# A change to a kernel

A Trainium2 kernel in raw Bass. Each change is traced through the code before it is run; then its result is given, and at the end why.

## The inputs

From the reference program:

~~~python
D_MODEL = 2048
BATCH = 1
SEQ = 256
DEPTH = 1
DEC_BATCH = 8
DEC_SEQ = 4
PAST_LEN = 1024
PAGE_SIZE = 128
HEAD_DIM = 128
A_GROUPS = ((128, 1), (512, 4), (2048, 16))
A_HPG = 2
A_HEADS = A_HPG * len(A_GROUPS)
A_QBLK = 128
B_HEADS = 4
B_BLOCK = 256
B_TOPK = 3
B_QBLK = 128
C_CHUNK = 128
C_GROUPS = 4
C_GROUP_DIM = 128
C_WIDTH = C_GROUPS * C_GROUP_DIM
D_WINDOWS = (2, 4, 8, 16)
D_GROUP_DIM = 128
D_WIDTH = len(D_WINDOWS) * D_GROUP_DIM
D_STATE = max(D_WINDOWS) - 1
D_FF = 5632
CONV_W = 3
REL_BUCKETS = 32
REL_MAX_EXACT = 16
REL_MAX_DIST = 2048
N_BIAS_HEADS = A_HEADS + B_HEADS
N_BRANCH = 4
EPS = 1e-6
NEG = -1e30
A_W = A_HEADS * HEAD_DIM
A_OUT = A_HPG * HEAD_DIM
B_W = B_HEADS * HEAD_DIM
OFF_AQ = 0
OFF_AK = OFF_AQ + A_W
OFF_AV = OFF_AK + A_W
OFF_BQ = OFF_AV + A_W
OFF_BK = OFF_BQ + B_W
OFF_BV = OFF_BK + B_W
OFF_C = OFF_BV + B_W
OFF_D = OFF_C + 2 * C_WIDTH
OFF_G = OFF_D + D_WIDTH
N_IN = OFF_G + N_BRANCH * D_MODEL
~~~

The reference program's inputs, by name, type and shape:

~~~text
x_prompt: float32 [1, 256, 2048]
x_sample: float32 [8, 4, 2048]
cache_win0: float32 [1, 8, 128, 2, 2, 128]
cache_win1: float32 [1, 8, 512, 2, 2, 128]
cache_win2: float32 [1, 8, 1024, 2, 2, 128]
cache_k: float32 [1, 80, 128, 4, 128]
cache_v: float32 [1, 80, 128, 4, 128]
page_table: int32 [8, 8]
state_pool: float32 [1, 8, 15, 512]
state_conv: float32 [1, 8, 2, 11264]
rel_bias_table: float32 [32, 10]
norm_mix_pre: float32 [1, 2048]
w_in: float32 [1, 2048, 13568]
c_ln_g: float32 [1, 512]
c_ws: float32 [1, 4, 128, 128]
c_bs: float32 [1, 4, 128]
d_w: float32 [1, 4, 128, 128]
d_scale: float32 [1, 512]
p_a: float32 [1, 256, 2048]
p_b: float32 [1, 512, 2048]
p_c: float32 [1, 512, 2048]
p_d: float32 [1, 512, 2048]
w_o: float32 [1, 2048, 2048]
norm_mix_post: float32 [1, 2048]
norm_ffn_pre: float32 [1, 2048]
w_up: float32 [1, 2048, 11264]
conv_w: float32 [1, 3, 11264]
conv_b: float32 [1, 11264]
w_down: float32 [1, 5632, 2048]
norm_ffn_post: float32 [1, 2048]
~~~

## The kernel

This version passes the check below. Parts that the changes do not touch are left out, as marked.

~~~python
from contextlib import ExitStack
import numpy as np
import concourse.bass as bass
from concourse import mybir
F32 = mybir.dt.float32
F32R = mybir.dt.float32r
I32 = mybir.dt.int32
ALU = mybir.AluOpType
ACT = mybir.ActivationFunctionType
AX = mybir.AxisListType
P = 128
D_MODEL, KC = 2048, 16
NP_TOK, NB, NT = 256, 8, 4
NS = NB * NT
# ... lines 15 to 17 left out
A_HEADS, B_HEADS, HPG = 6, 4, 2
N_HEADS = A_HEADS + B_HEADS
PAST, PAGE, NPG = 1024, 128, 8
WIN_LEN = (128, 512, 1024)
BLOCK_KEYS, N_BLOCKS = 256, 4
D_WIN = (2, 4, 8, 16)
# ... lines 24 to 36 left out
N_RAW, N_SPLIT = 4, 2
# ... lines 38 to 45 left out
class Count:
    def __init__(self, sem, known, key):
        self.sem, self.known, self.key = sem, known, key
        self.n, self.round = 0, None
    def step(self, name, by=1):
        self.n += by
        self.known[self.key, name] = (self.n, self.round)
        return by
    def begin(self, loop):
        self.start, self.round = self.n, loop
    def end(self, rounds):
        self.known[self.key, "per", self.round] = self.n - self.start
        self.n = self.start + rounds * (self.n - self.start)
        self.round = None
    def at(self, name, i=None, back=0):
        n, loop = self.known.get((self.key, name), (1, None))
        if loop is None:
            return n
        per = self.known.get((self.key, "per", loop), 0)
        n -= back * per
        assert n >= 0, (self.key, name)
        return n if i is None else i * per + n
def constants():
# ... lines 69 to 81 left out
    win0 = onehot(131 - i, i >= 3)
# ... lines 83 to 90 left out
    sample = np.concatenate([past, win0, win1, win2, own_causal.reshape(33, -1), own_self.reshape(33, -1)], 1)
    count = np.minimum(np.arange(16) + 1, np.array(D_WIN)[:, None])
# ... lines 93 to 102 left out
def build(nc, known, d, o, ctx):
    def sem(name):
        return ctx.enter_context(nc.semaphore(name))
# ... lines 106 to 108 left out
    R_Z = R_XN + 2 * KC * CH
    R_RAW = R_Z + 49152
    R_SPLIT = R_RAW + N_RAW * 8192
    R_M = R_SPLIT + 2 * N_SPLIT * 8192
    R_VTOK = R_M + N_O * CH
# ... lines 114 to 123 left out
        at = small[0]
# ... lines 125 to 157 left out
    QA = 176
    qpad_a = sb("qpad_a", [P, NB, QA], F32, R_VTOK + 13600)
    kv = [sb(f"kv{s}", [P, 4, 512], F32, R_Z + 8192 * s) for s in range(6)]
    bias_b = sb("bias_b", [16, PAST + NB * NS], F32, R_SPLIT)
    bias_a = sb("bias_a", [8, 320 + NB * 96], F32, R_SPLIT + 5120)
    kt_b = sb("kt_b", [P, 2, 512], F32, R_SPLIT + 9472)
    kt_a = sb("kt_a", [P, 4, 512], F32, R_SPLIT + 13568)
    L_b = sb("L_b", [16, PAST + NS], F32, R_SPLIT + 21760)
    L_a = sb("L_a", [8, 416], F32, R_SPLIT + 25984)
    pt_b = sb("pt_b", [P, 9, 16], F32, R_SPLIT + 27648)
    pt_a = sb("pt_a", [P, 8 + 32 + 32 + 24], F32, R_SPLIT + 28224)
    ob = sb("ob", [16, 512], F32, R_SPLIT + 28608)
    oa = sb("oa", [8, 256], F32, R_SPLIT + 30656)
# ... lines 171 to 191 left out
    ident = keep("ident", [P, P])
# ... lines 193 to 197 left out
    qpad_b = keep("qpad_b", [P, NB, 64])
    v_own = keep("v_own", [NS, 1280])
# ... lines 200 to 203 left out
    pages = keep("pages", [1, NB * NPG], I32)
# ... lines 205 to 211 left out
    col = keep("col", [P, 16])
    win0 = keep("win0", [P, 512])
    qs_b = keep("qs_b", [P, 64])
    qs_a = keep("qs_a", [P, QA])
# ... lines 216 to 219 left out
    NORM = {"mix_pre": 0, "mix_post": 16, "ffn_pre": 32, "ffn_post": 48, "c_ln": 64, "d_scale": 68}
    ps = nc.alloc_psum_tensor("ps", [P, 8, 512], F32)
    u_dram = nc.dram_tensor("u_dram", [N_HEADS, P, 384], F32)
    x_dram = nc.dram_tensor("x_dram", [P, KC, TOK], F32)
    def view(t, n_part, off, dims):
        a = t[:]
        return bass.AP(a.tensor, a.offset + off, [[a.ap[0][0], n_part]] + dims)
    pe = Count(sem("pe_done"), known, "pe")
    act = Count(sem("act_done"), known, "act")
    dve = Count(sem("dve_done"), known, "dve")
    pool = Count(sem("pool_done"), known, "pool")
    landed = {k: sem(f"landed_{k}") for k in
              ["prow", "nrow", "tab", "oh_prompt", "x", "u", "x_saved", "hist", "ws", "dw", "small", "pages",
               "oh_sample", "x_back", "crow", "win0"]}
    u_stored = [sem(f"u_stored{s}") for s in range(4)]
    w_landed = [sem(f"w_landed{s}") for s in range(N_RAW)]
    kv_landed = [sem(f"kv_landed{s}") for s in range(6)]
    stored = sem("stored")
# ... lines 238 to 243 stand in the diff
    m_copied = sem("m_copied")
    y_added = sem("y_added")
# ... lines 246 to 253 left out
    for slot in range(HPG):
# ... lines 255 to 257 left out
    for h in range(B_HEADS):
# ... lines 259 to 261 left out
    def unit_no(u0, per, i, j):
        if isinstance(i, int):
            return u0 + per * i + j, (u0 + per * i + j) // N_RAW, j % N_RAW, j % N_SPLIT
        return i * per + (u0 + j), i * (per // N_RAW) + (u0 + j) // N_RAW, j % N_RAW, j % N_SPLIT
    def ffn_unit(i, j):
# ... lines 267 to 272 stand in the diff
        sp.dma_start(x_nat[0:NS, 2, :], d["x_sample"].rearrange("n t c -> (n t) c")).then_inc(landed["x"], 16)
        def load(no, src):
            u, _, slot, _ = no
            if not isinstance(u, int) or u >= N_RAW:
                need = u - (N_RAW - 1)
                if not isinstance(need, int):
                    need = sp.snap(sp.to_reg(need))
                    sp.wait_ge(landed["x"], 32)
                sp.wait_ge(lo_ready, need)
# ... lines 282 to 295 left out
        sp.dma_start(U[:, :, :], bass.AP(u_dram.ap().tensor, P - 1, [[383, P], [P * 384, N_HEADS], [1, 256]]))\
            .then_inc(landed["u"], 16)
# ... lines 298 to 321 left out
        for g in range(3):
            L = WIN_LEN[g] + (NT if g == 2 else 0)
            dst = o[9 + g][0]
            for kv_i, src in ((0, k_tok[0:NS, 2, 256 * g:256 * g + 256]), (1, v_own[:, 256 * g:256 * g + 256])):
# ... lines 326 to 328 left out
        store(o[13][0].rearrange("n t h e -> (n t) (h e)"), v_own[:, 768:1280])
# ... lines 330 to 337 left out
        sp.wait_ge(dve.sem, dve.at(("P", NU - 1)))
        sp.wait_ge(pool.sem, pool.at("z_own"))
# ... lines 340 to 346 stand in the diff
                                         max_val=cache.shape[0] - 1)
# ... lines 348 to 369 stand in the diff
                    load(unit_no(U_MIX, 20, i, 5 * b + j),
                         rows(w_in, j * 512, SEG, i * UNIT_COLS + (OFF_G + b * D_MODEL)))
                load(unit_no(U_MIX, 20, i, 5 * b + 4), rows(d["p_" + "abcd"[b]][0], 0, P_CHUNKS[b], i * UNIT_COLS))
        with sp.Fori(0, 2) as i:
# ... lines 374 to 380 left out
        def down(i):
            for j in range(4):
                load(ffn_unit(i, 8 + j if not (isinstance(i, int) and i == 11) else j),
# ... lines 384 to 387 left out
        with sp.Fori(2, 11) as i:
# ... lines 389 to 409 left out
    def _(e):
        e.memset(ident[:, :], 0.0).then_inc(pool.sem, pool.step("ident0"))
        e.memset(ones[:, :], 1.0).then_inc(pool.sem, pool.step("ones"))
        e.wait_ge(pool.sem, pool.at("ident0"))
        e.affine_select(out=ident[:, :], in_=ident[:, :], compare_op=ALU.not_equal, fill=1.0, base=0,
                        pattern=[[-1, P]], channel_multiplier=1).then_inc(pool.sem, pool.step("ident"))
        e.wait_ge(pool.sem, pool.at("ident"))
# ... lines 417 to 444 left out
        e.wait_ge(landed["oh_sample"], 16)
        e.memset(qpad_b[:, :, :], 0.0).then_inc(pool.sem, pool.step("qb0"))
        e.memset(qpad_a[:, :, :], 0.0).then_inc(pool.sem, pool.step("qa0"))
        e.memset(pt_a[:, :], 0.0).then_inc(pool.sem, pool.step("pt_a0"))
        e.wait_ge(pool.sem, pool.at("qa0"))
        for h in range(B_HEADS):
            e.tensor_copy(view(qpad_b, P, 20 * h, [[64, NB], [1, NT]]),
                          z_own[:, Q_B + h, :].rearrange("p (n t) -> p n t", t=NT))\
                .then_inc(pool.sem, pool.step(("qb", h)))
        for g in range(3):
            for h in range(HPG):
                src = z_own[:, Q_A + 2 * g + h, :].rearrange("p (n t) -> p n t", t=NT)
                e.tensor_copy(view(qpad_a, P, 16 * g + 12 * h, [[QA, NB], [1, NT]]), src)\
                    .then_inc(pool.sem, pool.step(("qa", g, h)))
                if g:
# ... lines 460 to 472 stand in the diff
            e.memset(H[s][:, :, 0:2], 0.0).then_inc(pool.sem, pool.step(("H0", s)))
        with e.Fori(0, 11) as i:
# ... lines 475 to 488 left out
    def _(e):
        for name, dst, src in (
# ... lines 491 to 506 left out
            e.dma_start(dst, src).then_inc(landed[name], 16)
        def hi(no, k=SEG, n=UNIT_COLS):
# ... lines 509 to 512 left out
            e.activation(w_hi[s][:, 0:k, 0:n], w_raw[slot][:, 0:k, 0:n], ACT.Copy).then_inc(hi_ready, 1)
# ... lines 514 to 524 left out
        for c in range(1, KC, 2):
            e.wait_ge(pe.sem, pe.at(("xT", c)))
            e.activation(x_T[:, c, :], ps[:, 5, 0:TOK], ACT.Copy).then_inc(act.sem, act.step(("x_T", c)))
        e.wait_ge(dve.sem, dve.at(("x_T", KC - 2)))
        e.wait_ge(act.sem, act.at(("x_T", KC - 1)))
        e.dma_start(x_dram.ap(), x_T[:, :, :]).then_inc(landed["x_saved"], 16)
# ... lines 531 to 548 left out
        def z_out(g, side, n, done):
            e.wait_ge(unit_done, done)
            e.activation(Z[:, bass.ds(g * 4, n), :], ps[:, 4 * side:4 * side + n, 0:TOK], ACT.Copy).then_inc(z_copied, 1)
# ... lines 552 to 568 left out
        e.dma_start(ws_nat[:, :, :], d["c_ws"][0].rearrange("g t s -> t g s")).then_inc(landed["ws"], 16)
        e.wait_ge(lo_ready, U_MIX)
        e.dma_start(dw[:, :, :], d["d_w"][0].rearrange("g c e -> c g e")).then_inc(landed["dw"], 16)
        e.wait_ge(landed["u"], 16)
        e.dma_start(hist_rows[:, :], d["state_pool"][0].rearrange("n j c -> (n j) c")).then_inc(landed["hist"], 16)
# ... lines 574 to 588 left out
        e.activation(xd_rows[0:HIST, 0, :], ps[0:HIST, 7, :], ACT.Copy).then_inc(act.sem, act.step("xd_prompt"))
        e.activation(xd_rows[:, 1, :], ps[0:NS, 3, :], ACT.Copy).then_inc(act.sem, act.step("xd_own"))
        e.wait_ge(landed["x_saved"], 16)
        for c in range(4):
            e.wait_ge(pe.sem, pe.at(("dy", c)))
            e.activation(O[:, 10 + c, :], ps[:, (1, 2, 6, 7)[c], 0:TOK], ACT.Identity,
                         scale=gains[:, NORM["d_scale"] + c:NORM["d_scale"] + c + 1])\
                .then_inc(act.sem, act.step(("od", c)))
        def prompt_out(k):
            groups, oc, m = units[k]
            e.wait_ge(pe.sem, pe.at(("PV", k)))
            e.activation(O[:, oc, m * P:m * P + P], ps[:, 3 * (k % 2), 384:512], ACT.Copy)\
                .then_inc(act.sem, act.step(("O", k)))
        for k, (groups, oc, m) in enumerate(units):
            n = len(groups) * (m + 1) * P
            e.wait_ge(dve.sem, dve.at(("nm", k)))
            e.activation(Lp[:, k % 2, 0:n], Lp[:, k % 2, 0:n], ACT.Exp, bias=col[:, k % 2:k % 2 + 1],
                         accum_out=col[:, 2 + k % 2:3 + k % 2]).then_inc(act.sem, act.step(("E", k)))
            if k:
                prompt_out(k - 1)
            e.wait_ge(pe.sem, pe.at(("PT", k)))
# ... lines 610 to 642 stand in the diff
            e.activation(O_hi[:, 7 * h:7 * h + 7, :], O[:, 7 * h:7 * h + 7, :], ACT.Copy)\
                .then_inc(act.sem, act.step(("O_hi", h)))
        with e.Fori(0, 4) as i:
            for b in range(4):
# ... lines 647 to 654 left out
                first = NT if g < 2 else 0
                e.dma_start(o[9 + g][0, bass.ds(i * 2 + n0, nb), 0:WIN_LEN[g] - first],
                            d[f"cache_win{g}"][0, bass.ds(i * 2 + n0, nb), first:WIN_LEN[g]]).then_inc(copied, 16)
                hi(unit_no(U_MIX, 20, i, 5 * b + 6))
            e.wait_ge(merged_f, i + 1)
            e.activation(M_hi[:, bass.ds(i * 4, 4), :], acc[:, :, :], ACT.Copy).then_inc(merged_hi, 1)
        e.wait_ge(merged_lo, 4)
        e.dma_start(x1[:, :, :], x_dram.ap()).then_inc(landed["x_back"], 16)
        for c in range(8):
            rows_in = d["state_conv"][0].rearrange("n t c -> (n t) c")
            e.dma_start(crow[16 * c:16 * c + 16, :, :],
                        bass.AP(rows_in.tensor, rows_in.offset + c * P, [[2 * D_FF, 16], [8 * P, 11], [1, P]]))\
                .then_inc(landed["crow"], 16)
# ... lines 668 to 681 left out
        def h_out(i, s, done):
# ... lines 683 to 687 left out
            e.activation(H[s][:, :, 2:HS], src[:, :, 0:NP_TOK], ACT.Copy).then_inc(h_copied, 1)
            e.activation(view(H[s], P, HS + 2, [[HW, 4], [NT + 2, NB], [1, NT]]),
                         view(ps, P, 2048 * s + NP_TOK, [[512, 4], [NT, NB], [1, NT]]), ACT.Copy).then_inc(h_copied, 1)
        def act_high(i):
            e.wait_ge(act_f, i)
            e.activation(act_hi[:, :, 0:NP_TOK], hc[0][:, :, 0:NP_TOK], ACT.Copy).then_inc(act_hi_ready, 1)
            e.activation(view(act_hi, P, NP_TOK, [[TOK, 4], [NT, NB], [1, NT]]),
                         view(hc[0], P, HS, [[HW, 4], [NT + 2, NB], [1, NT]]), ACT.Copy).then_inc(act_hi_ready, 1)
# ... lines 696 to 742 left out
    def _(e):
# ... lines 744 to 805 left out
        e.scalar_tensor_tensor(out=vn[:, :, :], in0=view(ps, P, 6 * 512, [[0, 4], [1, TOK]]), scalar=-1.0 / 512,
                               in1=Z[:, V_C:X_D, :], op0=ALU.mult, op1=ALU.add).then_inc(dve.sem, dve.step("xc"))
        e.wait_ge(landed["x_saved"], 16)
# ... lines 809 to 822 left out
        e.reciprocal(stat[:, 2, :], stat[:, 1, :]).then_inc(dve.sem, dve.step("c_rstd"))
        e.wait_ge(dve.sem, dve.at("c_rstd"))
        for c in range(4):
            g = NORM["c_ln"] + c
            e.scalar_tensor_tensor(out=vn[:, c, :], in0=vn[:, c, :], scalar=gains[:, g:g + 1], in1=stat[:, 2, :],
                                   op0=ALU.mult, op1=ALU.mult).then_inc(dve.sem, dve.step(("vn", c)))
# ... lines 829 to 840 left out
        for m in range(3):
            e.wait_ge(pe.sem, pe.at(("mix", m)))
            t0, n = m * P, P if m < 2 else NS
            e.tensor_tensor(O[:, 6:10, t0:t0 + n], view(ps, P, (3 + m) * 512, [[n, 4], [1, n]]),
                            Z[:, U_C:V_C, t0:t0 + n], ALU.mult).then_inc(dve.sem, dve.step(("oc", m)))
        e.wait_ge(pool.sem, pool.at("s16"))
        sums = [xe_b, xe_a, xe_b, xe_a]
        for c in range(4):
            e.tensor_tensor(sums[c][:, c, HIST:HIST + 15], sums[c][:, c, HIST:HIST + 15],
                            ramp[:, 16 * c:16 * c + 15], ALU.mult).then_inc(dve.sem, dve.step(("ramp", c)))
        e.wait_ge(dve.sem, dve.at(("ramp", 3)))
        for c in range(4):
# ... lines 853 to 855 left out
            e.scalar_tensor_tensor(out=view(pooled, P, c * TOK + NP_TOK, [[NT, NB], [1, NT]]),
# ... lines 857 to 859 left out
                                   op0=ALU.mult, op1=ALU.subtract).then_inc(dve.sem, dve.step(("pooled", c)))
        def logits(k):
# ... lines 862 to 864 left out
            e.wait_ge(pe.sem, pe.at(("S", k)))
            if k >= 2:
                e.wait_ge(pe.sem, pe.at(("PT", k - 2)))
            e.scalar_tensor_tensor(out=view(Lp, P, 768 * (k % 2), [[nk, ng], [1, nk]]),
                                   in0=view(ps, P, 1536 * (k % 2), [[512, ng], [1, nk]]), scalar=SCALE,
                                   in1=view(U, P, h0 * 256 + 256 - nk, [[512, ng], [1, nk]]),
                                   op0=ALU.mult, op1=ALU.add).then_inc(dve.sem, dve.step(("L", k)))
# ... lines 872 to 874 left out
        def normalise(k):
# ... lines 876 to 881 left out
            e.tensor_scalar(Lp[:, k % 2, 0:n], Lp[:, k % 2, 0:n], col[:, 4 + k % 2:5 + k % 2], None, ALU.mult)\
                .then_inc(dve.sem, dve.step(("P", k)))
        e.wait_ge(landed["u"], 16)
# ... lines 885 to 896 left out
                          view(ps, 8, (3 * 512, 4 * 512, 4 * 512 + 256)[g], [[NS, NB], [1, NS]]))\
                .then_inc(dve.sem, dve.step(("bias_own", g)))
# ... lines 899 to 928 stand in the diff
            then(e.tensor_reduce(col[0:16, 11:12], col[0:16, 12:16], AX.X, ALU.max), "last")
            then(e.tensor_scalar(col[0:16, 12:16], col[0:16, 12:16], col[0:16, 11:12], NEG,
# ... lines 931 to 962 stand in the diff
            e.wait_ge(act.sem, act.at(("O_hi", h)))
            e.tensor_tensor(O_lo[:, 7 * h:7 * h + 7, :], O[:, 7 * h:7 * h + 7, :],
                            O_hi[:, 7 * h:7 * h + 7, :].bitcast(F32), ALU.subtract)\
                .then_inc(dve.sem, dve.step(("O_lo", h)))
        with e.Fori(0, 4) as i:
            def merge(b):
# ... lines 969 to 973 left out
                e.tensor_tensor(dst[:, :, :], ps[:, 4:8, 0:TOK], sig[:, :, :], ALU.mult).then_inc(p_used, 1)
                if b:
# ... lines 976 to 978 left out
                    e.tensor_tensor(acc[:, :, :], acc[:, :, :], tmp[:, :, :], ALU.add)\
# ... lines 980 to 1000 left out
        e.wait_ge(landed["x_back"], 16)
# ... lines 1002 to 1011 left out
        def conv_pair(i, s, k):
# ... lines 1013 to 1016 left out
            for tap in range(3):
                for c in (k, k + 1):
# ... lines 1019 to 1021 left out
                    if tap == 0:
                        e.tensor_scalar(dst, src, w[0], w[3], ALU.mult, ALU.add).then_inc(conv_step, 1)
# ... lines 1024 to 1040 left out
        def y_add(i, j, no):
            e.wait_ge(unit_done, no[0] + 1)
            e.wait_ge(y_added, i * 4 + (j - 0))
            e.tensor_tensor(m_T[:, 4 * j:4 * j + 4, :], ps[:, 4 * (j % 2):4 * (j % 2) + 4, 0:TOK],
                            m_T[:, 4 * j:4 * j + 4, :], ALU.add).then_inc(y_added, 1)
# ... lines 1046 to 1107 left out
    def _(e):
        def turn(dst, src, n):
            return e.transpose(dst, src, ident[0:n, 0:n])
# ... lines 1111 to 1116 left out
        def unit(no, x_hi, x_lo, k0, side, first, last, k=SEG, n=4):
# ... lines 1118 to 1128 left out
        e.wait_ge(pool.sem, pool.at("ident"))
# ... lines 1130 to 1192 left out
        e.wait_ge(landed["ws"], 16)
# ... lines 1194 to 1202 left out
        e.wait_ge(landed["hist"], 16)
# ... lines 1204 to 1214 left out
        e.wait_ge(landed["small"], 16 * 5)
# ... lines 1216 to 1219 left out
        for m in range(3):
# ... lines 1221 to 1224 left out
            bias = view(bs, 1, 0, [[1, 512]]) if m < 2 else view(bs_own, 1, 0, [[1, 128]])
# ... lines 1226 to 1231 left out
        e.wait_ge(landed["dw"], 16)
# ... lines 1233 to 1243 left out
            mm.then_inc(pe.sem, pe.step(("S", k)))
# ... lines 1245 to 1247 left out
        for k, (groups, oc, m) in enumerate(units):
            if k + 1 < NU:
                logits(k + 1)
            blocks = [(g, b) for g in range(len(groups)) for b in range(m + 1)]
            e.wait_ge(dve.sem, dve.at(("P", k)))
# ... lines 1253 to 1258 left out
            for n, (g, b) in enumerate(blocks):
                v = groups[g][2]
                mm = e.matmul(ps[:, 3 * (k % 2), 384:512], v_tok[:, b, v * P:v * P + P],
                              PTp[:, k % 2, n * P:n * P + P], start=n == 0, stop=n == len(blocks) - 1)
            mm.then_inc(pe.sem, pe.step(("PV", k)))
        e.wait_ge(landed["oh_sample"], 16)
        e.wait_ge(act.sem, act.at(("O", NU - 1)))
        def head_rows(h0, nh, t=None):
            return view(tab_t, 33, t * 40 + h0 * 4, [[1, 4 * nh]]) if t is not None \
# ... lines 1268 to 1278 left out
        biased(ps[0:8, 3, 0:256], 0, 2, S_CAUSAL, 256, 256)
        biased(ps[0:8, 4, 0:256], 2, 2, S_SELF, 256, 256)
# ... lines 1281 to 1386 stand in the diff
                         start=False, stop=False)
            for r in range(4):
                e.matmul(ps[0:8, 6, 0:256], pt_a[0:64, 40 + 8 * r:48 + 8 * r], kv[3][0:64, r, 256:512],
                         start=False, stop=False)
# ... lines 1391 to 1410 stand in the diff
                for j in range(4):
                    unit(unit_no(U_MIX, 20, i, 5 * b + j), xn_hi, xn_lo, 4 * j, 0, j == 0, j == 3)
# ... lines 1413 to 1415 left out
        with e.Fori(0, 2) as i:
# ... lines 1417 to 1426 left out
        e.wait_ge(landed["crow"], 16 * 8)
# ... lines 1428 to 1502 left out
~~~

## The check

Each version is built for the chip and then run in the instruction-level simulator with its race detector on. The run must end, and the outputs must be finite and agree with the reference within bounds. A version can fail by a data race, a semaphore race, a deadlock, NaN or inf, wrong values, a read of memory that it has not written, or a refusal by the build. The simulator fills memory that was never written with NaN and refuses most reads of bytes that still belong to an earlier tile.

## Change 1, to the kernel above

~~~diff
--- before.py
+++ after.py
@@ -238,6 +238,9 @@
     copied = sem("copied")
     n_stored = [0]
     hi_ready, lo_ready, unit_done = sem("hi_ready"), sem("lo_ready"), sem("unit_done")
+    keys_turned, scored = sem("keys_turned"), sem("scored")
+    keys_even, keys_odd = sem("keys_even"), sem("keys_odd")
+    q_put = sem("q_put")
     z_copied = sem("z_copied")
     sig_ready, p_used = sem("sig_ready"), sem("p_used")
     merge_step, merged_f, merged_hi, merged_lo = sem("merge_step"), sem("merged_f"), sem("merged_hi"), sem("merged_lo")
@@ -267,6 +270,14 @@
         if isinstance(i, int) and i == 0:
             return unit_no(U_FFN, 12, 0, j)
         return unit_no(U_FFN - 4, 12, i, j)
+    def sample_steps(i, last):
+        def name(x):
+            return ("last", x) if last else x
+        def at(count, x, back=0):
+            if not last:
+                return count.at(x, i, back=back)
+            return count.at(x, NB - 2) if back else count.at(("last", x))
+        return name, at
     @block.sync
     def _(sp):
         sp.dma_start(x_nat[:, 0:2, :], d["x_prompt"][0].rearrange("(m p) c -> p m c", p=P)).then_inc(landed["x"], 16)
@@ -340,7 +351,8 @@
         sp.wait_ge(stored, n_stored[0])
         sp.dma_start(oh_sample[:, :], d["c_sample"]).then_inc(landed["oh_sample"], 16)
         sp.wait_ge(landed["pages"], 16)
-        with sp.Fori(0, NB) as i:
+        def sample_loads(i):
+            first = isinstance(i, int)
             def page_loads(cache, half, slot):
                 for q in range(4):
                     page = sp.value_load(pages[0:1, bass.ds(i * NPG + (4 * half + q), 1)], min_val=0,
@@ -348,22 +360,28 @@
                     sp.dma_start(kv[slot][:, q:q + 1, :], cache[bass.ds(page, 1)].rearrange("a p h e -> p a (h e)"))\
                         .then_inc(kv_landed[slot], 16)
             for half in range(2):
-                need = sp.snap(sp.to_reg(pe.at(("kT", 4 * half + 3), i, back=1)))
+                if not first:
+                    need = sp.snap(sp.to_reg(i * 8 + (4 * half - 4)))
+                    sp.wait_ge(landed["pages"], 16)
+                    sp.wait_ge(keys_turned, need)
+                page_loads(d["cache_k"][0], half, half)
+            if not first:
+                need = sp.snap(sp.to_reg(pe.at("pv_b", i, back=1)))
                 sp.wait_ge(landed["pages"], 16)
                 sp.wait_ge(pe.sem, need)
-                page_loads(d["cache_k"][0], half, half)
-            need = sp.snap(sp.to_reg(pe.at("pv_b", i, back=1)))
-            sp.wait_ge(landed["pages"], 16)
-            sp.wait_ge(pe.sem, need)
             for half in range(2):
                 page_loads(d["cache_v"][0], half, 4 + half)
-            sp.wait_ge(pe.sem, pe.at("pv_a", i, back=1))
+            if not first:
+                sp.wait_ge(pe.sem, pe.at("pv_a", i, back=1))
             sp.dma_start(kv[2][:, :, :], d["cache_win1"][0, bass.ds(i, 1)]
                          .rearrange("a (p r) k h e -> p (a r) (k h e)", r=4)).then_inc(kv_landed[2], 16)
             sp.dma_start(kv[3][0:64, :, :], d["cache_win2"][0, bass.ds(i, 1)]
                          .rearrange("a (p r) k h e -> p (a r) (k h e)", r=16)[:, 0:4, :]).then_inc(kv_landed[3], 16)
             sp.dma_start(win0[:, :], d["cache_win0"][0, bass.ds(i, 1)].rearrange("a p k h e -> p (a k h e)"))\
                 .then_inc(landed["win0"], 16)
+        sample_loads(0)
+        with sp.Fori(1, NB) as i:
+            sample_loads(i)
         with sp.Fori(0, 4) as i:
             for b in range(4):
                 for j in range(4):
@@ -460,13 +478,16 @@
                     e.tensor_copy(view(qpad_a, P, 48 + 64 * (g - 1) + 36 * h, [[QA, NB], [9, NT]]), src)\
                         .then_inc(pool.sem, pool.step(("qa9", g, h)))
         e.wait_ge(pool.sem, pool.at(("qa9", 2, 1)))
-        pool.begin("sample")
-        with e.Fori(0, NB) as i:
-            e.wait_ge(pe.sem, pe.at("own_b", i, back=1))
-            e.tensor_copy(qs_b[:, :], view(qpad_b, P, i * 64, [[1, 64]])).then_inc(pool.sem, pool.step("qs_b"))
-            e.wait_ge(pe.sem, pe.at("s_a", i, back=1))
-            e.tensor_copy(qs_a[:, :], view(qpad_a, P, i * QA, [[1, QA]])).then_inc(pool.sem, pool.step("qs_a"))
-        pool.end(NB)
+        def sample_queries(i):
+            if not isinstance(i, int):
+                e.wait_ge(pe.sem, pe.at("own_b", i, back=1))
+            e.tensor_copy(qs_b[:, :], view(qpad_b, P, i * 64, [[1, 64]])).then_inc(q_put, 1)
+            if not isinstance(i, int):
+                e.wait_ge(pe.sem, pe.at("s_a", i, back=1))
+            e.tensor_copy(qs_a[:, :], view(qpad_a, P, i * QA, [[1, QA]])).then_inc(q_put, 1)
+        sample_queries(0)
+        with e.Fori(1, NB) as i:
+            sample_queries(i)
         e.wait_ge(dve.sem, dve.at("hist_c"))
         e.wait_ge(dve.sem, dve.at(("ffn_pre", "lo", 3)))
         for s in range(2):
@@ -610,33 +631,48 @@
             e.activation(PTp[:, k % 2, 0:n], view(ps, P, 6 * 512, [[1, n]]), ACT.Copy)\
                 .then_inc(act.sem, act.step(("pt", k)))
         prompt_out(NU - 1)
+        def even_keys(n8, q):
+            e.wait_ge(keys_turned, n8 + (q + 1))
+            e.activation(kt_b[:, 0, :], ps[:, q % 3, :], ACT.Copy).then_inc(keys_even, 1)
+        def sample(i, last):
+            name, at = sample_steps(i, last)
+            for b in (0, 2):
+                e.wait_ge(pe.sem, at(pe, ("kTa", b)))
+                e.activation(kt_a[:, b, :], ps[:, (8 + b) % 3, :], ACT.Copy).then_inc(act.sem, act.step(name(("kt_a", b))))
+            if not last:
+                even_keys(i * 8 + 8, 0)
+                even_keys(i * 8 + 8, 2)
+            e.wait_ge(dve.sem, at(dve, "nm_b"))
+            e.activation(L_b[:, :], L_b[:, :], ACT.Exp, bias=col[0:16, 0:1], accum_out=col[0:16, 1:2])\
+                .then_inc(act.sem, act.step(name("E_b")))
+            e.wait_ge(pe.sem, at(pe, "ptb"))
+            e.activation(pt_b[:, 0:8, :], view(ps, P, 7 * 512, [[16, 8], [1, 16]]), ACT.Copy)\
+                .then_inc(act.sem, act.step(name("pt_b0")))
+            e.activation(pt_b[0:NS, 8, :], ps[0:NS, 7, 128:144], ACT.Copy).then_inc(act.sem, act.step(name("pt_b")))
+            if not last:
+                even_keys(i * 8 + 8, 4)
+            e.wait_ge(dve.sem, at(dve, "nm_a"))
+            e.activation(L_a[:, :], L_a[:, :], ACT.Exp, bias=col[0:8, 3:4], accum_out=col[0:8, 4:5])\
+                .then_inc(act.sem, act.step(name("E_a")))
+            e.wait_ge(pe.sem, at(pe, "pv_b"))
+            e.wait_ge(dve.sem, at(dve, "rs_b"))
+            e.activation(ob[:, :], ps[0:16, 3, :], ACT.Identity, scale=col[0:16, 2:3])\
+                .then_inc(act.sem, act.step(name("ob")))
+            e.wait_ge(pe.sem, at(pe, "pv_a"))
+            e.wait_ge(dve.sem, at(dve, "rs_a"))
+            e.activation(oa[:, :], ps[0:8, 6, 0:256], ACT.Identity, scale=col[0:8, 5:6])\
+                .then_inc(act.sem, act.step(name("oa")))
+            if not last:
+                even_keys(i * 8 + 8, 6)
+        for q in range(0, 8, 2):
+            even_keys(0, q)
         act.begin("sample")
-        with e.Fori(0, NB) as i:
-            for q in range(0, 8, 2):
-                e.wait_ge(pe.sem, pe.at(("kT", q), i))
-                e.activation(kt_b[:, 0, :], ps[:, q % 4, :], ACT.Copy).then_inc(act.sem, act.step(("kt_b", q)))
-            for b in (0, 2):
-                e.wait_ge(pe.sem, pe.at(("kTa", b), i))
-                e.activation(kt_a[:, b, :], ps[:, b, :], ACT.Copy).then_inc(act.sem, act.step(("kt_a", b)))
-            e.wait_ge(dve.sem, dve.at("nm_b", i))
-            e.activation(L_b[:, :], L_b[:, :], ACT.Exp, bias=col[0:16, 0:1], accum_out=col[0:16, 1:2])\
-                .then_inc(act.sem, act.step("E_b"))
-            e.wait_ge(pe.sem, pe.at("ptb", i))
-            e.activation(pt_b[:, 0:8, :], view(ps, P, 7 * 512, [[16, 8], [1, 16]]), ACT.Copy)\
-                .then_inc(act.sem, act.step("pt_b0"))
-            e.activation(pt_b[0:NS, 8, :], ps[0:NS, 7, 128:144], ACT.Copy).then_inc(act.sem, act.step("pt_b"))
-            e.wait_ge(dve.sem, dve.at("nm_a", i))
-            e.activation(L_a[:, :], L_a[:, :], ACT.Exp, bias=col[0:8, 3:4], accum_out=col[0:8, 4:5])\
-                .then_inc(act.sem, act.step("E_a"))
-            e.wait_ge(pe.sem, pe.at("pv_b", i))
-            e.wait_ge(dve.sem, dve.at("rs_b", i))
-            e.activation(ob[:, :], ps[0:16, 4, :], ACT.Identity, scale=col[0:16, 2:3]).then_inc(act.sem, act.step("ob"))
-            e.wait_ge(pe.sem, pe.at("pv_a", i))
-            e.wait_ge(dve.sem, dve.at("rs_a", i))
-            e.activation(oa[:, :], ps[0:8, 6, 0:256], ACT.Identity, scale=col[0:8, 5:6]).then_inc(act.sem, act.step("oa"))
-        act.end(NB)
-        e.wait_ge(pe.sem, pe.at("ota", NB - 1))
-        e.wait_ge(dve.sem, dve.at("o_a", NB - 1))
+        with e.Fori(0, NB - 1) as i:
+            sample(i, False)
+        act.end(NB - 1)
+        sample(NB - 1, True)
+        e.wait_ge(pe.sem, pe.at(("last", "ota")))
+        e.wait_ge(dve.sem, dve.at(("last", "o_a")))
         for j in range(2):
             hi(unit_no(U_MIX, 20, 0, j))
         for h in range(2):
@@ -899,30 +935,34 @@
         e.tensor_copy(bias_b[:, PAST:PAST + NB * NS], ps[0:16, 5, 0:NB * NS]).then_inc(dve.sem, dve.step("bias"))
         e.wait_ge(dve.sem, dve.at("bias"))
         e.wait_ge(pool.sem, pool.at("pt_a0"))
-        dve.begin("sample")
-        with e.Fori(0, NB) as i:
-            def then(ins, name):
-                ins.then_inc(dve.sem, dve.step(name))
-                e.wait_ge(dve.sem, dve.at(name, i))
-            for q in range(1, 8, 2):
-                e.wait_ge(pe.sem, pe.at(("kT", q), i))
-                e.tensor_copy(kt_b[:, 1, :], ps[:, q % 4, :]).then_inc(dve.sem, dve.step(("kt_b", q)))
-            e.wait_ge(pe.sem, pe.at(("S_b", 7), i))
-            e.wait_ge(pe.sem, pe.at("ptb", i, back=1))
+        def odd_keys(n8, q):
+            e.wait_ge(keys_turned, n8 + (q + 1))
+            e.tensor_copy(kt_b[:, 1, :], ps[:, q % 3, :]).then_inc(keys_odd, 1)
+        def sample(i, last):
+            name, at = sample_steps(i, last)
+            def window_keys(b):
+                n = 512 if b == 1 else 256
+                e.wait_ge(pe.sem, at(pe, ("kTa", b)))
+                e.tensor_copy(kt_a[:, b, 0:n], ps[:, (8 + b) % 3, 0:n]).then_inc(dve.sem, dve.step(name(("kt_a", b))))
+            def then(ins, x):
+                ins.then_inc(dve.sem, dve.step(name(x)))
+                e.wait_ge(dve.sem, at(dve, x))
+            e.wait_ge(scored, i * 8 + 8)
+            e.wait_ge(pe.sem, at(pe, "ptb", back=1))
             e.tensor_reduce(col[0:16, 6:10], view(ps, 16, 4 * 512, [[BLOCK_KEYS, N_BLOCKS], [1, BLOCK_KEYS]]),
-                            AX.X, ALU.add).then_inc(dve.sem, dve.step("blocks"))
+                            AX.X, ALU.add).then_inc(dve.sem, dve.step(name("blocks")))
+            window_keys(1)
             e.scalar_tensor_tensor(out=L_b[:, 0:PAST], in0=view(ps, 16, 4 * 512, [[1, PAST]]), scalar=SCALE,
                                    in1=bias_b[:, 0:PAST], op0=ALU.mult, op1=ALU.add)\
-                .then_inc(dve.sem, dve.step("L_b0"))
-            e.wait_ge(pe.sem, pe.at("own_b", i))
+                .then_inc(dve.sem, dve.step(name("L_b0")))
+            e.wait_ge(pe.sem, at(pe, "own_b"))
             e.scalar_tensor_tensor(out=L_b[:, PAST:PAST + NS], in0=ps[0:16, 7, 0:NS], scalar=SCALE,
                                    in1=view(bias_b, 16, i * NS + PAST, [[1, NS]]), op0=ALU.mult, op1=ALU.add)\
-                .then_inc(dve.sem, dve.step("L_b"))
-            for b in (1, 3):
-                n = 512 if b == 1 else 256
-                e.wait_ge(pe.sem, pe.at(("kTa", b), i))
-                e.tensor_copy(kt_a[:, b, 0:n], ps[:, b, 0:n]).then_inc(dve.sem, dve.step(("kt_a", b)))
-            e.wait_ge(dve.sem, dve.at("L_b", i))
+                .then_inc(dve.sem, dve.step(name("L_b")))
+            window_keys(3)
+            if not last:
+                odd_keys(i * 8 + 8, 1)
+            e.wait_ge(dve.sem, at(dve, "L_b"))
             then(e.tensor_reduce(col[0:16, 10:11], col[0:16, 6:10], AX.X, ALU.min), "least")
             then(e.scalar_tensor_tensor(out=col[0:16, 12:16], in0=col[0:16, 6:10], scalar=col[0:16, 10:11],
                                         in1=rank[:, :], op0=ALU.is_equal, op1=ALU.mult), "ranks")
@@ -931,32 +971,44 @@
                                  ALU.is_equal, ALU.mult), "drop")
             then(e.tensor_tensor(L_b[:, 0:PAST], L_b[:, 0:PAST],
                                  view(col, 16, 12, [[1, N_BLOCKS], [0, BLOCK_KEYS]]), ALU.add), "masked")
-            e.tensor_reduce(col[0:16, 0:1], L_b[:, :], AX.X, ALU.max, negate=True).then_inc(dve.sem, dve.step("nm_b"))
-            e.wait_ge(pe.sem, pe.at("s_a", i))
+            e.tensor_reduce(col[0:16, 0:1], L_b[:, :], AX.X, ALU.max, negate=True).then_inc(dve.sem, dve.step(name("nm_b")))
+            e.wait_ge(pe.sem, at(pe, "s_a"))
             e.scalar_tensor_tensor(out=L_a[:, 0:320], in0=ps[0:8, 6, 0:320], scalar=SCALE, in1=bias_a[:, 0:320],
-                                   op0=ALU.mult, op1=ALU.add).then_inc(dve.sem, dve.step("L_a0"))
+                                   op0=ALU.mult, op1=ALU.add).then_inc(dve.sem, dve.step(name("L_a0")))
             then(e.scalar_tensor_tensor(out=L_a[:, 320:416], in0=ps[0:8, 6, 320:416], scalar=SCALE,
                                         in1=view(bias_a, 8, i * 96 + 320, [[1, 96]]),
                                         op0=ALU.mult, op1=ALU.add), "L_a")
-            e.tensor_reduce(col[0:8, 3:4], L_a[:, :], AX.X, ALU.max, negate=True).then_inc(dve.sem, dve.step("nm_a"))
-            e.wait_ge(act.sem, act.at("E_b", i))
-            e.reciprocal(col[0:16, 2:3], col[0:16, 1:2]).then_inc(dve.sem, dve.step("rs_b"))
-            e.wait_ge(act.sem, act.at("E_a", i))
-            e.reciprocal(col[0:8, 5:6], col[0:8, 4:5]).then_inc(dve.sem, dve.step("rs_a"))
-            e.wait_ge(pe.sem, pe.at("pta", i))
-            e.tensor_copy(pt_a[:, 0:8], ps[:, 5, 0:8]).then_inc(dve.sem, dve.step("pt_a0"))
-            e.tensor_copy(view(pt_a, P, 8, [[4, HPG], [9, NT]]), view(ps, P, 5 * 512 + 8, [[4, HPG], [1, NT]]))\
-                .then_inc(dve.sem, dve.step("pt_a1"))
-            e.tensor_copy(view(pt_a, 64, 40, [[4, HPG], [9, NT]]), view(ps, 64, 5 * 512 + 16, [[4, HPG], [1, NT]]))\
-                .then_inc(dve.sem, dve.step("pt_a2"))
-            e.tensor_copy(pt_a[0:NS, 72:96], ps[0:NS, 5, 24:48]).then_inc(dve.sem, dve.step("pt_a"))
-            e.wait_ge(pe.sem, pe.at("otb", i))
+            e.tensor_reduce(col[0:8, 3:4], L_a[:, :], AX.X, ALU.max, negate=True)\
+                .then_inc(dve.sem, dve.step(name("nm_a")))
+            if not last:
+                odd_keys(i * 8 + 8, 3)
+            e.wait_ge(act.sem, at(act, "E_b"))
+            e.reciprocal(col[0:16, 2:3], col[0:16, 1:2]).then_inc(dve.sem, dve.step(name("rs_b")))
+            if not last:
+                odd_keys(i * 8 + 8, 5)
+            e.wait_ge(act.sem, at(act, "E_a"))
+            e.reciprocal(col[0:8, 5:6], col[0:8, 4:5]).then_inc(dve.sem, dve.step(name("rs_a")))
+            e.wait_ge(pe.sem, at(pe, "pta"))
+            e.tensor_copy(pt_a[:, 0:8], ps[:, 7, 160:168]).then_inc(dve.sem, dve.step(name("pt_a0")))
+            e.tensor_copy(view(pt_a, P, 8, [[4, HPG], [9, NT]]), view(ps, P, 7 * 512 + 168, [[4, HPG], [1, NT]]))\
+                .then_inc(dve.sem, dve.step(name("pt_a1")))
+            e.tensor_copy(view(pt_a, 64, 40, [[4, HPG], [9, NT]]), view(ps, 64, 7 * 512 + 176, [[4, HPG], [1, NT]]))\
+                .then_inc(dve.sem, dve.step(name("pt_a2")))
+            e.tensor_copy(pt_a[0:NS, 72:96], ps[0:NS, 7, 184:208]).then_inc(dve.sem, dve.step(name("pt_a")))
+            if not last:
+                odd_keys(i * 8 + 8, 7)
+            e.wait_ge(pe.sem, at(pe, "ota"))
             e.tensor_copy(view(O, P, i * NT + (2 * TOK + NP_TOK), [[TOK, B_HEADS], [1, NT]]),
-                          view(ps, P, 7 * 512, [[20, B_HEADS], [1, NT]])).then_inc(dve.sem, dve.step("o_b"))
-            e.wait_ge(pe.sem, pe.at("ota", i))
+                          view(ps, P, 7 * 512, [[20, B_HEADS], [1, NT]])).then_inc(dve.sem, dve.step(name("o_b")))
             e.tensor_copy(view(O, P, i * NT + NP_TOK, [[TOK, HPG], [1, NT]]),
-                          view(ps, P, 5 * 512, [[12, HPG], [1, NT]])).then_inc(dve.sem, dve.step("o_a"))
-        dve.end(NB)
+                          view(ps, P, 7 * 512 + 64, [[12, HPG], [1, NT]])).then_inc(dve.sem, dve.step(name("o_a")))
+        for q in range(1, 8, 2):
+            odd_keys(0, q)
+        dve.begin("sample")
+        with e.Fori(0, NB - 1) as i:
+            sample(i, False)
+        dve.end(NB - 1)
+        sample(NB - 1, True)
         for j in range(2):
             lo(unit_no(U_MIX, 20, 0, j))
         for h in range(2):
@@ -1281,106 +1333,118 @@
         biased(ps[0:8, 4, 256:512], 4, 2, S_SELF, 256, 256)
         biased(ps[0:16, 5, 0:256], A_HEADS, 4, S_CAUSAL, 256, 256).then_inc(pe.sem, pe.step("bias_a"))
         e.wait_ge(dve.sem, dve.at("bias"))
-        pe.begin("sample")
-        with e.Fori(0, NB) as i:
-            def scores_b(q):
-                half, h = q // 4, q % 4
-                k = dve if q % 2 else act
-                e.wait_ge(k.sem, k.at(("kt_b", q), i))
-                if q == 0:
-                    e.wait_ge(act.sem, act.at("ob", i, back=1))
-                if q == 4:
-                    e.wait_ge(dve.sem, dve.at("o_a", i, back=1))
-                e.matmul(ps[0:16, 4 + half, :], qs_b[:, 16 * h:16 * h + 16], kt_b[:, q % 2, :],
-                         start=h == 0, stop=h == 3).then_inc(pe.sem, pe.step(("S_b", q)))
-            e.wait_ge(pool.sem, pool.at("qs_b", i))
-            for q in range(8):
-                half, h = q // 4, q % 4
-                if h == 0:
-                    e.wait_ge(kv_landed[half], i * 64 + 64)
-                k = dve if q % 2 else act
-                if q < 4:
-                    e.wait_ge(k.sem, k.at(("kt_a", q), i, back=1))
+        def turn_keys(n, q, at):
+            half, h = q // 4, q % 4
+            if h == 0:
+                e.wait_ge(kv_landed[half], n * 64 + 64)
+            if q >= 3:
+                e.wait_ge(keys_even if q % 2 else keys_odd, n * 4 + ((q - 3) // 2 + 1))
+            elif at is not None:
+                k = dve if q % 2 == 0 else act
+                e.wait_ge(k.sem, at(k, ("kt_a", q + 1)))
+            for pg in range(4):
+                mm = turn(ps[:, q % 3, pg * P:pg * P + P], kv[half][:, pg, h * P:h * P + P], P)
+            mm.then_inc(keys_turned, 1)
+        def scores(n, q, at):
+            half, h = q // 4, q % 4
+            e.wait_ge(keys_odd if q % 2 else keys_even, n * 4 + (q // 2 + 1))
+            if q == 0:
+                e.wait_ge(q_put, n * 2 + 1)
+                if at is not None:
+                    e.wait_ge(dve.sem, at(dve, "L_b0"))
+            e.matmul(ps[0:16, 4 + half, :], qs_b[:, 16 * h:16 * h + 16], kt_b[:, q % 2, :],
+                     start=h == 0, stop=h == 3).then_inc(scored, 1)
+        def keys(n, q0, q1, at):
+            for q in range(q0, q1):
+                turn_keys(n, q, at)
+                if q:
+                    scores(n, q - 1, at)
+        def sample(i, last):
+            name, at = sample_steps(i, last)
+            nxt = i + 1
+            e.wait_ge(kv_landed[2], i * 16 + 16)
+            for h in range(2):
+                if h:
+                    e.wait_ge(keys_even, i * 4 + 4)
                 else:
-                    e.wait_ge(k.sem, k.at(("kt_b", q - 4), i))
-                for pg in range(4):
-                    mm = turn(ps[:, q % 4, pg * P:pg * P + P], kv[half][:, pg, h * P:h * P + P], P)
-                mm.then_inc(pe.sem, pe.step(("kT", q)))
-                if q:
-                    scores_b(q - 1)
-            scores_b(7)
-            e.wait_ge(dve.sem, dve.at("o_b", i, back=1))
+                    e.wait_ge(keys_odd, i * 4 + 3)
+                for r in range(4):
+                    mm = turn(ps[:, (8 + h) % 3, r * P:r * P + P], kv[2][:, r, h * P:h * P + P], P)
+                mm.then_inc(pe.sem, pe.step(name(("kTa", h))))
+            e.wait_ge(pool.sem, pool.at("ident"))
+            e.wait_ge(kv_landed[3], i * 16 + 16)
+            e.wait_ge(keys_odd, i * 4 + 4)
+            for h in range(2):
+                for r in range(4):
+                    c = (4 * h + r) * 64
+                    mm = turn(ps[:, 1, c:c + 64], kv[3][0:64, r, h * P:h * P + P], 64)
+            mm.then_inc(pe.sem, pe.step(name(("kTa", 2))))
+            e.wait_ge(landed["win0"], i * 16 + 16)
+            e.wait_ge(act.sem, at(act, ("kt_a", 0)))
+            for h in range(2):
+                mm = turn(ps[:, 2, h * P:h * P + P], win0[:, h * P:h * P + P], P)
+            mm.then_inc(pe.sem, pe.step(name(("kTa", 3))))
+            e.wait_ge(dve.sem, at(dve, "o_a", back=1))
             for h in range(4):
                 mm = e.matmul(ps[0:16, 7, 0:NS], qs_b[:, 16 * h:16 * h + 16], z_own[:, K_B + h, :],
                               start=h == 0, stop=h == 3)
-            mm.then_inc(pe.sem, pe.step("own_b"))
-            e.wait_ge(kv_landed[2], i * 16 + 16)
-            for h in range(2):
-                k = dve if h else act
-                e.wait_ge(k.sem, k.at(("kt_b", 4 + h), i))
-                for r in range(4):
-                    mm = turn(ps[:, h, r * P:r * P + P], kv[2][:, r, h * P:h * P + P], P)
-                mm.then_inc(pe.sem, pe.step(("kTa", h)))
-            e.wait_ge(pool.sem, pool.at("ident"))
-            e.wait_ge(kv_landed[3], i * 16 + 16)
-            e.wait_ge(act.sem, act.at(("kt_b", 6), i))
-            for h in range(2):
-                for r in range(4):
-                    at = (4 * h + r) * 64
-                    mm = turn(ps[:, 2, at:at + 64], kv[3][0:64, r, h * P:h * P + P], 64)
-            mm.then_inc(pe.sem, pe.step(("kTa", 2)))
-            e.wait_ge(landed["win0"], i * 16 + 16)
-            e.wait_ge(dve.sem, dve.at(("kt_b", 7), i))
-            for h in range(2):
-                mm = turn(ps[:, 3, h * P:h * P + P], win0[:, h * P:h * P + P], P)
-            mm.then_inc(pe.sem, pe.step(("kTa", 3)))
-            e.wait_ge(pool.sem, pool.at("qs_a", i))
-            e.wait_ge(act.sem, act.at("oa", i, back=1))
+            mm.then_inc(pe.sem, pe.step(name("own_b")))
+            e.wait_ge(q_put, i * 2 + 2)
+            e.wait_ge(act.sem, at(act, "oa", back=1))
             for g in range(3):
                 for h in range(2):
                     e.matmul(ps[0:8, 6, 320 + 32 * g:352 + 32 * g], qs_a[:, 16 * g + 8 * h:16 * g + 8 * h + 8],
                              z_own[:, K_A + 2 * g + h, :], start=h == 0, stop=h == 1)
+            if not last:
+                keys(nxt, 0, 2, at)
             for b in (0, 2):
-                e.wait_ge(act.sem, act.at(("kt_a", b), i))
-            e.wait_ge(dve.sem, dve.at(("kt_a", 1), i))
+                e.wait_ge(act.sem, at(act, ("kt_a", b)))
+            e.wait_ge(dve.sem, at(dve, ("kt_a", 1)))
             for h in range(2):
                 for r in range(4):
-                    at = 48 + 8 * (4 * h + r)
-                    e.matmul(ps[0:8, 6, 128:256], qs_a[:, at:at + 8], kt_a[:, h, r * P:r * P + P],
+                    c = 48 + 8 * (4 * h + r)
+                    e.matmul(ps[0:8, 6, 128:256], qs_a[:, c:c + 8], kt_a[:, h, r * P:r * P + P],
                              start=h + r == 0, stop=h + r == 4)
             for h in range(2):
                 for r in range(4):
-                    at, c = 112 + 8 * (4 * h + r), (4 * h + r) * 64
-                    e.matmul(ps[0:8, 6, 256:320], qs_a[:, at:at + 8], kt_a[:, 2, c:c + 64],
+                    c, k = 112 + 8 * (4 * h + r), (4 * h + r) * 64
+                    e.matmul(ps[0:8, 6, 256:320], qs_a[:, c:c + 8], kt_a[:, 2, k:k + 64],
                              start=h + r == 0, stop=h + r == 4)
-            e.wait_ge(dve.sem, dve.at(("kt_a", 3), i))
+            e.wait_ge(dve.sem, at(dve, ("kt_a", 3)))
             for h in range(2):
                 mm = e.matmul(ps[0:8, 6, 0:128], qs_a[:, 8 * h:8 * h + 8], kt_a[:, 3, h * P:h * P + P],
                               start=h == 0, stop=h == 1)
-            mm.then_inc(pe.sem, pe.step("s_a"))
-            need = e.snap(e.to_reg(act.at("E_b", i)))
+            mm.then_inc(pe.sem, pe.step(name("s_a")))
+            if not last:
+                keys(nxt, 2, 4, at)
+            def value(x):
+                return x if isinstance(x, int) else e.snap(e.to_reg(x))
+            need = value(at(act, "E_b"))
             e.wait_ge(pool.sem, pool.at("ident"))
             e.wait_ge(act.sem, need)
             for pg in range(8):
                 turn(ps[:, 7, 16 * pg:16 * pg + 16], L_b[:, pg * P:pg * P + P], 16)
-            turn(ps[0:NS, 7, 128:144], L_b[:, PAST:PAST + NS], 16).then_inc(pe.sem, pe.step("ptb"))
-            e.wait_ge(act.sem, act.at("pt_b", i))
+            turn(ps[0:NS, 7, 128:144], L_b[:, PAST:PAST + NS], 16).then_inc(pe.sem, pe.step(name("ptb")))
+            if not last:
+                keys(nxt, 4, 6, at)
+            e.wait_ge(act.sem, at(act, "pt_b"))
+            need = value(at(act, "E_a"))
+            e.wait_ge(pool.sem, pool.at("ident"))
+            e.wait_ge(act.sem, need)
+            turn(ps[:, 7, 160:168], L_a[:, 0:128], 8)
+            turn(ps[:, 7, 168:176], L_a[:, 128:256], 8)
+            turn(ps[0:64, 7, 176:184], L_a[:, 256:320], 8)
+            for g in range(3):
+                mm = turn(ps[0:NS, 7, 184 + 8 * g:192 + 8 * g], L_a[:, 320 + 32 * g:352 + 32 * g], 8)
+            mm.then_inc(pe.sem, pe.step(name("pta")))
+            e.wait_ge(act.sem, at(act, "ob", back=1))
             for pg in range(8):
                 if pg % 4 == 0:
                     e.wait_ge(kv_landed[4 + pg // 4], i * 64 + 64)
-                e.matmul(ps[0:16, 4, :], pt_b[:, pg, :], kv[4 + pg // 4][:, pg % 4, :], start=pg == 0, stop=False)
-            e.matmul(ps[0:16, 4, :], pt_b[0:NS, 8, :], v_own[:, 768:1280], start=False, stop=True)\
-                .then_inc(pe.sem, pe.step("pv_b"))
-            need = e.snap(e.to_reg(act.at("E_a", i)))
-            e.wait_ge(pool.sem, pool.at("ident"))
-            e.wait_ge(act.sem, need)
-            turn(ps[:, 5, 0:8], L_a[:, 0:128], 8)
-            turn(ps[:, 5, 8:16], L_a[:, 128:256], 8)
-            turn(ps[0:64, 5, 16:24], L_a[:, 256:320], 8)
-            for g in range(3):
-                mm = turn(ps[0:NS, 5, 24 + 8 * g:32 + 8 * g], L_a[:, 320 + 32 * g:352 + 32 * g], 8)
-            mm.then_inc(pe.sem, pe.step("pta"))
-            e.wait_ge(dve.sem, dve.at("pt_a", i))
+                e.matmul(ps[0:16, 3, :], pt_b[:, pg, :], kv[4 + pg // 4][:, pg % 4, :], start=pg == 0, stop=False)
+            e.matmul(ps[0:16, 3, :], pt_b[0:NS, 8, :], v_own[:, 768:1280], start=False, stop=True)\
+                .then_inc(pe.sem, pe.step(name("pv_b")))
+            e.wait_ge(dve.sem, at(dve, "pt_a"))
             e.matmul(ps[0:8, 6, 0:256], pt_a[:, 0:8], win0[:, 256:512], start=True, stop=False)
             for r in range(4):
                 e.matmul(ps[0:8, 6, 0:256], pt_a[:, 8 + 8 * r:16 + 8 * r], kv[2][:, r, 256:512],
@@ -1391,20 +1455,30 @@
             for g in range(3):
                 mm = e.matmul(ps[0:8, 6, 0:256], pt_a[0:NS, 72 + 8 * g:80 + 8 * g], v_own[:, 256 * g:256 * g + 256],
                               start=False, stop=g == 2)
-            mm.then_inc(pe.sem, pe.step("pv_a"))
-            need = e.snap(e.to_reg(act.at("ob", i)))
+            mm.then_inc(pe.sem, pe.step(name("pv_a")))
+            if not last:
+                keys(nxt, 6, 8, at)
+            need = value(at(act, "ob"))
             e.wait_ge(pool.sem, pool.at("ident"))
             e.wait_ge(act.sem, need)
             for h in range(4):
                 mm = turn(ps[:, 7, 16 * h:16 * h + 16], ob[:, h * P:h * P + P], 16)
-            mm.then_inc(pe.sem, pe.step("otb"))
-            need = e.snap(e.to_reg(act.at("oa", i)))
+            mm.then_inc(pe.sem, pe.step(name("otb")))
+            need = value(at(act, "oa"))
             e.wait_ge(pool.sem, pool.at("ident"))
             e.wait_ge(act.sem, need)
             for h in range(2):
-                mm = turn(ps[:, 5, 8 * h:8 * h + 8], oa[:, h * P:h * P + P], 8)
-            mm.then_inc(pe.sem, pe.step("ota"))
-        pe.end(NB)
+                mm = turn(ps[:, 7, 64 + 8 * h:72 + 8 * h], oa[:, h * P:h * P + P], 8)
+            mm.then_inc(pe.sem, pe.step(name("ota")))
+            if not last:
+                scores(nxt, 7, at)
+        keys(0, 0, 8, None)
+        scores(0, 7, None)
+        pe.begin("sample")
+        with e.Fori(0, NB - 1) as i:
+            sample(i, False)
+        pe.end(NB - 1)
+        sample(NB - 1, True)
         with e.Fori(0, 4) as i:
             for b in range(4):
                 e.wait_ge(sig_ready, i * 4 + b)
~~~

### Trace

1. Hunks in order.
 - New semaphores `keys_turned`, `scored`, `keys_even`, `keys_odd`, `q_put`.
 - `sample_steps` supplies names and counts for loop samples 0..6 and for the peeled sample 7.
 - SP: sample 0's loads are peeled, and K loads are guarded by `keys_turned`.
 - Pool: the `qs_b`/`qs_a` copies count on `q_put`, with trip 0 peeled.
 - ACT: `even_keys` runs for the next sample inside the current one. `ob` reads bank 3.
 - DVE: `odd_keys` is interleaved the same way. `pt_a` and both output copies read bank 7.
 - PE: `turn_keys`, `scores` and `keys` pipeline sample n+1 inside sample n. Key banks are q % 3, window keys use banks 2, 0, 1, 2, `pv_b` uses bank 3, and the `L_a` and `oa` transposes use bank 7.

2. Counts. `at(x, i)` gives n + i*per, where n is the first trip's value. `back=1` at i = 0 gives n - per, at most the loop's start count, so it is already met or soon will be. In sample 7, `count.at(x, NB - 2)` is n + 6*per, which is sample 6. Steps there are recorded as `("last", x)` and read under that key. The prologue increments only the new semaphores, before `begin`, so the bases agree.

3. SP guards. Trip 1, half 0 waits for 8 + 0 - 4 = 4 turns, which are sample 0's q 0..3 that read `kv[0]`. Half 1 waits for 8. Trip 7 waits for 52 and 56, and sample 6's halves end at 6*8+4 = 52 and 56. V waits for `pv_b` of i-1, and the window loads wait for `pv_a` of i-1. `kv_landed[0]` and `kv_landed[1]` each reach n*64+64 before their turns, and the reload follows those turns, so two samples' DMAs never share an open count.

4. Could peeling sample 0 lose a real wait? The old `back=1` waits at i = 0 asked for PE counts near the end of the prompt. `kv` fills R_Z's 49152 bytes, the region of `Z`. SP still waits for `("P", NU - 1)`, which follows the last prompt score, and for `z_own`. The intervening lines and `Z`'s allocation are left out. By the printed names, the later prompt matmuls read `v_tok` and `PTp`, not `Z`. Nothing printed shows a reader left open.

5. Three key banks. Turns q = 0..7 use 0,1,2,0,1,2,0,1. Turn 3 waits `keys_even` n*4+1 (copy 0), turn 4 waits `keys_odd` n*4+1 (copy 1), turn 7 waits `keys_even` n*4+3 (copy 4). Window 0 in bank 2 waits `keys_odd` i*4+3 (copy 5). Window 1 in bank 0 waits `keys_even` i*4+4 (copy 6). Window 2 in bank 1 waits `keys_odd` i*4+4 (copy 7). Window 3 in bank 2 waits for `kt_a` 0. Next turns 0, 1, 2 wait for `kt_a` 1 (DVE), 2 (ACT), 3 (DVE), the readers of banks 0, 1, 2. Every reuse has its reader's wait. The readers' (8+b)%3 gives 2, 0, 1, 2, which agrees.

6. Is `kt_b` with two slots overwritten too early? Copy q overwrites slot q%2, last read by score q-2. PE issues score q-2 before turn q, and the Trainium skill's tensor engine page says matmuls start and complete in program order, so `keys_turned` n*8+q+1 covers it. Across samples, score 6 precedes next turn 0, and `scores(nxt, 7, at)` ends sample i before turn 1 of the sample after. Closed.

7. Score banks 4 and 5. Next score 0 waits `L_b0`, whose cumulative DVE count also covers `blocks`. Both groups stay open across other matmuls, and a start in the same bank and quadrant would clear their bits, as the PSUM page of the Trainium skill says. `pv_b` is now in bank 3 and the `L_a` transposes in bank 7, so nothing else lands in 4 or 5 while they are open.

8. Bank 7.
 - `own_b` waits for previous `o_a`.
 - The `L_b` transposes wait for `E_b`, which follows `nm_b` and hence the `own_b` read.
 - `pta` (columns 160..207) is issued after `pt_b`, so ACT has left the bank.
 - `otb` comes after PE waited for `pt_a`, so DVE has left.
 - `ota` (64..79) does not touch otb's 0..63, and DVE reads both after `ota`.
 No collision remains. In bank 3, `pv_b` waits for the previous `ob`. In bank 6 the own scores wait for the previous `oa`, and `pv_a` follows `pt_a`.

9. Queries. Pool writes `qs_b` for i+1 after `own_b` of i, whereas scores of i+1 now read it before `own_b` of i+1. Score 0 waits `q_put` n*2+1: 1 for n = 0, 3 for n = 1, 15 for n = 7. Those are exactly the `qs_b` copies. `qs_a` is waited at i*2+2 and rewritten after `s_a`. One engine increments and PE waits, so no ambiguity arises.

10. Deadlock, one middle trip.
 - PE passes windows 0..3, `own_b`, next turns 0 and 1 and score 0. These need `kt_a` 1 and 2, even copy 0 and `L_b0`, all reachable.
 - `s_a` needs `kt_a` 3, issued before odd copy 1.
 - Score 1 needs odd copy 1, placed before `nm_b`. Score 2 needs even copy 2, before `E_b`.
 - `ptb` follows. Score 3 needs odd copy 3, which waits only for turn 3, and score 4 needs even copy 4, after `pt_b`.
 - Score 5 needs odd copy 5, after `E_b`. Score 6 needs even copy 6, after `oa`, and `pv_a` is already issued.
 - Score 7 needs odd copy 7, placed before DVE's wait for `ota`.
 No cycle. Sample 7 skips all next-sample work, and no engine waits for it.

11. Shared SBUF state. `L_b` is rewritten after previous `ptb`. `L_a` is rewritten after `ota`. `rs_b` of i+1 follows `E_b` of i+1, which on ACT's FIFO follows `ob` of i. The accumulator columns are rewritten only after nm of the new sample, later than the reciprocals. `ob`, `oa`, `pt_a` and `pt_b` are written behind PE steps later than their old readers.

12. Exit. ACT waits for `("last","ota")` and `("last","o_a")` before `hi` and `O_hi`, and DVE has itself waited for `ota` before `lo` reuses R_SPLIT. Operands keep legal shapes: PSUM transposes stay fp32 and Pool touches only SBUF. Register pressure from more loop expressions cannot be totalled from the printed lines.

13. Weighing: no fault was found. The riskiest new access is next score 0 overwriting bank 4 while DVE reads it for the current sample, closed by `e.wait_ge(dve.sem, at(dve, "L_b0"))`. What remains is the hidden part around SP's first loads and the builder's register limit. The forecast is a pass.

Verdict before the run: it passes the check (chance of passing: 83 in 100).

### Result

The version passed the check.

## Why change 1 passed

A near version failed with a data race:

~~~text
PsumBankConflict: PSUM bank conflict (core 0): DVE READ(ps) and the earlier PE WRITE(ps) both use PSUM bank 7, partitions 0-31, and nothing orders them: the earlier instruction is PE instruction #2488 and engine DVE is only synchronized with PE instructions through #2486.
Prior Instruction I-5540 :  PE Matmult out=[dt.float32@ps_set+3656:[[4096, 128], [1, 8]]] in=[dt.float32@ident_125_set:[[128, 8], [1, 8]], dt.float32@oa_101_set+128:[[256, 8], [1, 128]]] start_tensor_calc=True stop_tensor_calc=True is_transpose=True tile_size=(32, 128) tile_position=(0, 0)  update:S[pe_done]++1
[cut]
~~~

From that version to this one:

~~~diff
--- before.py
+++ after.py
@@ -998,8 +998,7 @@
             if not last:
                 odd_keys(i * 8 + 8, 7)
-            e.wait_ge(pe.sem, at(pe, "otb"))
+            e.wait_ge(pe.sem, at(pe, "ota"))
             e.tensor_copy(view(O, P, i * NT + (2 * TOK + NP_TOK), [[TOK, B_HEADS], [1, NT]]),
                           view(ps, P, 7 * 512, [[20, B_HEADS], [1, NT]])).then_inc(dve.sem, dve.step(name("o_b")))
-            e.wait_ge(pe.sem, at(pe, "ota"))
             e.tensor_copy(view(O, P, i * NT + NP_TOK, [[TOK, HPG], [1, NT]]),
                           view(ps, P, 7 * 512 + 64, [[12, HPG], [1, NT]])).then_inc(dve.sem, dve.step(name("o_a")))
~~~

The easiest place to break is PSUM bank 7. The change moves the `oa` transposes there from bank 5, beside the `ob` transposes. PE issues `otb` and then `ota`, so DVE must not read the bank once only `otb` is done. The line that prevents it is `e.wait_ge(pe.sem, at(pe, "ota"))`, placed before the `o_b` copy.

The near version waited there for `at(pe, "otb")` and for `ota` only before `o_a`. Its message names a DVE read of `ps` in bank 7 against PE instruction #2488, with DVE synchronized through #2486. The write at `ps_set+3656` is 7*512 + 72, and its input is `oa` at +128, so it is the second `oa` transpose. The cut message does not print the DVE instruction; it is likely the `o_b` copy. That copy reads columns 0..63 in four-column pieces 20 apart, and the write covers 72..79, so no bytes overlap. The rule is by bank and 32-partition quadrant: it comes from the message and from the PSUM page of the Trainium skill.

The kernel before the change kept `oa` transposes in bank 5 and `ob` transposes in bank 7, so a wait for `otb` was enough there. On the return side, `own_b` waits for the previous `o_a` before PE writes bank 7 again.

The trace in hindsight. The forecast was right. Step 8 decided it: "DVE reads both after `ota`" is the ordering the near version lacked, though step 13 ranked bank 4 and `L_b0` as the riskier access. No step of it fails. The recount agrees: guards of 4 and 8 at trip 1, 52 and 56 at trip 7, `q_put` of 1, 3 and 15, key banks q % 3, and window banks 2, 0, 1, 2. Step 4 rested partly on left-out lines about `Z` and the prompt's readers, and step 12 left register pressure open; the pass settles both for this build and simulator. No chip run is shown.

To carry over. When a change moves results of two PE steps into one PSUM bank, check that the first result's reader waits for the last PE write into that bank and quadrant before it reads, or that PE waits for that reader before it writes there again, even where the columns are disjoint.
